# A change to a kernel

A Trainium2 kernel in Tile. Each change is traced through the code before it is run; then its result is given, and at the end why.

## The inputs

From the reference program:

~~~python
D_MODEL = 2048
BATCH = 1
SEQ = 256
DEPTH = 1
PLE_DIM = 256
ATTN_HEADS = 8
ATTN_HEAD_DIM = 128
ATTN_BLOCK = 128
MLSTM_HEADS = 4
MLSTM_QK_DIM = 128
MLSTM_V_DIM = 256
MLSTM_CHUNK = 64
CONV_WIDTH = 4
ATTN_WIDTH = ATTN_HEADS * ATTN_HEAD_DIM
MLSTM_QK_WIDTH = MLSTM_HEADS * MLSTM_QK_DIM
MLSTM_WIDTH = MLSTM_HEADS * MLSTM_V_DIM
MIX_WIDTH = ATTN_WIDTH + MLSTM_WIDTH
D_FF = -(-8 * D_MODEL // (3 * 256)) * 256
IN_WIDTHS = (ATTN_WIDTH, ATTN_WIDTH, ATTN_WIDTH, ATTN_HEADS,
             MLSTM_QK_WIDTH, MLSTM_QK_WIDTH, MLSTM_WIDTH, MLSTM_HEADS, MLSTM_HEADS, MLSTM_WIDTH)
IN_COLS = sum(IN_WIDTHS)
EPS = 1e-6
kernel_name = 'fox_mlstm_parallel_hybrid_block'
_first_inputs = setup_inputs
_narrow_inputs = setup_inputs
~~~

The reference program's inputs, by name, type and shape:

~~~text
x: float32 [1, 256, 2048]
p: float32 [1, 1, 256, 256]
w_norm_mix: float32 [1, 2048]
w_in: float32 [1, 2048, 6160]
fox_f_bias: float32 [1, 8]
q_norm_w: float32 [1, 128]
k_norm_w: float32 [1, 128]
mlstm_conv_w: float32 [1, 4, 1024]
mlstm_conv_b: float32 [1, 1024]
mlstm_i_bias: float32 [1, 4]
mlstm_f_bias: float32 [1, 4]
mlstm_out_norm_w: float32 [1, 1024]
w_out: float32 [1, 2048, 2048]
w_norm_ffn: float32 [1, 2048]
w_ffn_gate: float32 [1, 2048, 5632]
w_ffn_up: float32 [1, 2048, 5632]
w_ffn_down: float32 [1, 5632, 2048]
w_norm_ple: float32 [1, 2048]
w_ple_gate: float32 [1, 2048, 2048]
w_ple_proj: float32 [1, 256, 2048]
w_ple_post_norm: float32 [1, 2048]
~~~

## The kernel

This version passes the check below.

~~~python
from contextlib import ExitStack, contextmanager
import concourse.bass as bass
import concourse.tile as tile
from concourse import mybir
from concourse.masks import make_identity
F32 = mybir.dt.float32
F32R = mybir.dt.float32r
BF16 = mybir.dt.bfloat16
I32 = mybir.dt.int32
AF = mybir.ActivationFunctionType
ALU = mybir.AluOpType
AX = mybir.AxisListType
P = 128
EPS = 1e-6
NEG = -1e30
def block_kernel(ctx, tc, x, p, w_norm_mix, w_in, fox_f_bias, q_norm_w, k_norm_w, conv_w, conv_b,
                 i_bias, f_bias, out_norm_w, w_out, w_norm_ffn, w_gate, w_up, w_down, w_norm_ple,
                 w_ple_gate, w_ple_proj, w_ple_post, out):
    nc = tc.nc
    x, p, out = x[0], p[0, 0], out[0]
    w_in, w_out, w_gate, w_up, w_down = w_in[0], w_out[0], w_gate[0], w_up[0], w_down[0]
    w_ple_gate, w_ple_proj = w_ple_gate[0], w_ple_proj[0]
    D = x.shape[1]
    DFF = w_gate.shape[1]
    KD = D // P
    const = ctx.enter_context(tc.tile_pool(name="const", bufs=1))
    res = ctx.enter_context(tc.tile_pool(name="res", bufs=1))
    act = ctx.enter_context(tc.tile_pool(name="act", bufs=8))
    wpool = ctx.enter_context(tc.tile_pool(name="wpool", bufs=4))
    small = ctx.enter_context(tc.tile_pool(name="small", bufs=2))
    ps = ctx.enter_context(tc.tile_pool(name="ps", bufs=2, space=bass.MemoryType.PSUM))
    ident = const.tile([P, P], F32, name="ident")
    make_identity(nc, ident)
    rows_a = const.tile([16, P], F32, name="rows_a")
    nc.sync.dma_start(out=rows_a, in_=w_norm_mix[0].rearrange("(a c) -> a c", c=P))
    warm = const.tile([P, 1], F32, name="warm")
    nc.vector.memset(warm, 0.0)
    nc.scalar.activation(warm, warm, AF.Copy)
    xres = res.tile([P, 2, D], F32, name="xres")
    x_v = x.rearrange("(b p) k -> p b k", p=P)
    def load_x(c0, c1):
        nc.sync.dma_start(out=xres[:, :, c0:c1], in_=x_v[:, :, c0:c1])
    rows_b = const.tile([82, P], F32, name="rows_b")
    def load_rows_b():
        r0 = 0
        for src in (w_norm_ffn[0], w_norm_ple[0], out_norm_w[0], conv_w[0].rearrange("t c -> (t c)"), conv_b[0],
                    q_norm_w[0], k_norm_w[0]):
            nr = src.shape[0] // P
            nc.gpsimd.dma_start(out=rows_b[r0:r0 + nr, :], in_=src.rearrange("(a c) -> a c", c=P))
            r0 += nr
    gb = const.tile([P, 16], F32, name="gb")
    nc.gpsimd.dma_start(out=gb[:, 0:8], in_=fox_f_bias[0].partition_broadcast(P))
    nc.gpsimd.dma_start(out=gb[:, 8:12], in_=f_bias[0].partition_broadcast(P))
    nc.gpsimd.dma_start(out=gb[:, 12:16], in_=i_bias[0].partition_broadcast(P))
    vec_a = const.tile([P, 16], F32, name="vec_a")
    vec_b = const.tile([P, 82], F32, name="vec_b")
    def load_vec(rows, vec, n):
        t = ps.tile([P, 512], F32, name="tr")
        nc.tensor.transpose(t[:, 0:n], rows, ident[0:n, 0:n])
        nc.vector.tensor_copy(vec, t[:, 0:n])
    v_ffn, v_ple, v_on, v_cw, v_cb = 0, 16, 32, 40, 72
    v_q, v_k = 80, 81
    @contextmanager
    def in_order(engines):
        traced = nc.cur_bb.bb.instructions
        start = len(traced)
        yield
        last = {}
        for ins in list(traced[start:]):
            if ins.engine in engines:
                if ins.engine in last:
                    tc.add_manual_dep(ins, last[ins.engine].name,
                                      mybir.DependencyInfo(mybir.DependencyClass.NoSync, mybir.DependencyReason.DATA),
                                      reason="in_order")
                last[ins.engine] = ins
    def rsqrt(y, ss, scale, shape):
        v = small.tile(shape, F32, name="rs_v")
        t = small.tile(shape, F32, name="rs_t")
        nc.vector.tensor_scalar(v, ss, scale, EPS, ALU.mult, ALU.add)
        nc.vector.tensor_scalar(t.bitcast(I32), v.bitcast(I32), 1, None, ALU.logical_shift_right)
        nc.vector.tensor_scalar(y.bitcast(I32), t.bitcast(I32), -1, 0x5f3759df, ALU.mult, ALU.add)
        for _ in range(3):
            nc.vector.tensor_tensor(t, y, y, op=ALU.mult)
            nc.vector.scalar_tensor_tensor(t, v, -0.5, t, op0=ALU.mult, op1=ALU.mult)
            nc.vector.scalar_tensor_tensor(y, t, 1.5, y, op0=ALU.add, op1=ALU.mult)
    def sumsq(dst, src):
        sq = small.tile([P, 512], BF16, name="sq")
        n = src.shape[-1]
        nc.scalar.activation(sq[:, 0:n], src, AF.Square, accum_out=dst)
    def new_act():
        return (act.tile([P, 4, 256], F32R, name="act_h"), act.tile([P, 4, 256], F32R, name="act_l"))
    def split(dst, k, nk, src, scale=None):
        hi, lo = dst[0][:, k:k + nk, :], dst[1][:, k:k + nk, :]
        if scale is None:
            nc.scalar.copy(hi, src)
            nc.vector.tensor_tensor(lo, src, hi.bitcast(F32), op=ALU.subtract)
        else:
            nc.scalar.activation(hi, src, AF.Copy, scale=scale)
            nc.vector.scalar_tensor_tensor(lo, src, scale, hi.bitcast(F32), op0=ALU.mult, op1=ALU.subtract)
    bg = []
    class Task:
        def __init__(self, steps, after=()):
            self.steps, self.after, self.done = steps, after, False
            bg.append(self)
    def advance(width):
        for t in list(bg):
            if width and all(a.done for a in t.after):
                width -= 1
                if next(t.steps, bg) is bg:
                    t.done = True
                    bg.remove(t)
    def finish():
        while bg:
            advance(2)
    def transpose_in(dst, srcs, k0, scales):
        n = len(scales)
        for j0 in range(0, n, 2):
            if j0:
                yield
            t = ps.tile([P, 2, 256], F32, name="tr")
            for j in range(2):
                for b in range(2):
                    nc.tensor.transpose(t[:, j, b * P:(b + 1) * P], srcs(b, j0 + j), ident)
            if scales[j0] is None:
                split(dst, k0 + j0, 2, t)
            else:
                for j in range(2):
                    split(dst, k0 + j0 + j, 1, t[:, j:j + 1, :], scales[j0 + j])
    def transpose_by_blocks(dst, tmp, srcs, scales):
        for b in range(2):
            src = srcs(b).rearrange("p (k c) -> p k c", c=P)
            for i in range(4):
                yield
                for j in range(4):
                    nc.vector.transpose(tmp[32 * j:32 * j + 32, :, b * P + 32 * i:b * P + 32 * i + 32],
                                        src[32 * i:32 * i + 32, :, 32 * j:32 * j + 32])
        for k in range(0, 4, 2):
            yield
            if scales[k] is None:
                split(dst, k, 2, tmp[:, k:k + 2, :])
            else:
                for j in (k, k + 1):
                    split(dst, j, 1, tmp[:, j:j + 1, :], scales[j])
    def linear(w, acts, c0, n, pieces=None, before=None, load=None, width=2):
        po = [ps.tile([P, 512], F32, name=f"acc{b}") for b in range(2)]
        total = w.shape[0] // P
        if pieces is None:
            step = 1024 // n if n < 512 else 2
            pieces = [(k, min(step, total - k)) for k in range(0, total, step)]
        count = 0
        for kt, nk in pieces:
            if before is None:
                advance(width)
            def piece(name, dt):
                return wpool.tile([P, 1024], dt, name=name)[:, 0:nk * n].rearrange("p (k n) -> p k n", k=nk)
            if load is not None:
                load(kt)
            wr = piece("wr", F32)
            nc.sync.dma_start(out=wr, in_=w[kt * P:(kt + nk) * P, c0:c0 + n].rearrange("(k p) n -> p k n", p=P))
            wh, wl = piece("wh", F32R), piece("wl", F32R)
            nc.scalar.copy(wh, wr)
            nc.vector.tensor_tensor(wl, wr, wh.bitcast(F32), op=ALU.subtract)
            if before is not None:
                before(kt, nk)
            for j in range(nk):
                ah, al = acts[(kt + j) // 4]
                kk = (kt + j) % 4
                count += 1
                for b in range(2):
                    s = slice(b * P, (b + 1) * P)
                    nc.tensor.matmul(po[b][:, 0:n], ah[:, kk, s], wh[:, j, :], start=count == 1, stop=False)
                    nc.tensor.matmul(po[b][:, 0:n], ah[:, kk, s], wl[:, j, :], start=False, stop=False)
                    nc.tensor.matmul(po[b][:, 0:n], al[:, kk, s], wh[:, j, :], start=False, stop=count == total)
        return [t[:, 0:n] for t in po]
    with tc.tile_pool(name="mixp", bufs=1) as mp:
        acts_x = [new_act() for _ in range(4)]
        qs_w = const.tile([P, 1], F32, name="qs_w")
        ss_x = const.tile([P, 2, 4], F32, name="ss_x")
        rstd1 = const.tile([P, 2], F32, name="rstd1")
        x_cols = {0: 0, 1: 256, **{k: 256 + k * 128 for k in range(2, KD - 2, 2)}}
        def x_cols_at(kt):
            if kt in x_cols:
                load_x(x_cols[kt], x_cols[kt] + 256)
        x_pairs = iter(range(0, KD, 2))
        def x_pair():
            k = next(x_pairs, None)
            if k is not None:
                for _ in transpose_in(acts_x[k // 4], lambda b, j: xres[:, b, (k + j) * P:(k + j + 1) * P], k % 4,
                                      [vec_a[:, k + j:k + j + 1] for j in range(2)]):
                    pass
        def x_piece(kt, nk):
            if kt != 1:
                x_pair()
        def x_stats():
            for c in range(4):
                for b in range(2):
                    sumsq(ss_x[:, b, c:c + 1], xres[:, b, c * 512:(c + 1) * 512])
            ssr = small.tile([P, 2], F32, name="ssr")
            nc.vector.tensor_reduce(ssr, ss_x, axis=AX.X, op=ALU.add)
            rsqrt(rstd1, ssr, 1.0 / D, [P, 2])
        tasks = {}
        def params():
            load_rows_b()
            yield
            yield
            load_vec(rows_b, vec_b, 82)
            nc.vector.tensor_scalar(qs_w, vec_b[:, v_q:v_q + 1], float(P) ** -0.5, None, ALU.mult)
        def qk_norm(s, dT, vec):
            ss = small.tile([P, 2, 4], F32, name="ss_qk")
            rr = small.tile([P, 2, 4], F32, name="r_qk")
            for b in range(2):
                for h in range(4):
                    sumsq(ss[:, b, h:h + 1], s[:, b, h * P:(h + 1) * P])
                yield
            rsqrt(rr, ss, 1.0 / P, [P, 2, 4])
            for b in range(2):
                yield
                sv = s[:, b, :].rearrange("p (h d) -> p h d", d=P)
                nc.vector.tensor_tensor(sv, sv, rr[:, b, :].unsqueeze(2).broadcast_to([P, 4, P]), op=ALU.mult)
            for j0 in range(0, 4, 2):
                yield
                t = ps.tile([P, 2, 256], F32, name="tr")
                for j in range(2):
                    for b in range(2):
                        nc.tensor.transpose(t[:, j, b * P:(b + 1) * P], s[:, b, (j0 + j) * P:(j0 + j + 1) * P], ident)
                nc.scalar.activation(dT[:, j0:j0 + 2, :], t, AF.Copy, scale=vec)
        def qk_proj(c0, which, before=None):
            first = [(0, 1), (1, 1)] + [(k, 2) for k in range(2, KD, 2)]
            if before is None:
                po = linear(w_in, acts_x, c0, 512)
            else:
                with in_order((mybir.EngineType.Activation, mybir.EngineType.DVE)):
                    load_vec(rows_a, vec_a, 16)
                    po = linear(w_in, acts_x, c0, 512, before=before, load=x_cols_at, pieces=first)
                    x_stats()
                tasks["params"] = Task(params())
            s = mp.tile([P, 2, 512], F32, name="qs", bufs=2)
            for b in range(2):
                nc.scalar.activation(s[:, b, :], po[b], AF.Copy, scale=rstd1[:, b:b + 1])
            dT = mp.tile([P, 4, 256], F32, name="qkT", bufs=4)
            return dT, Task(qk_norm(s, dT, qs_w if which == "q" else vec_b[:, v_k:v_k + 1]), [tasks["params"]])
        q0 = qk_proj(0, "q", x_piece)
        k0 = qk_proj(1024, "k")
        sA = mp.tile([P, 2, 1032], F32, name="m8", bufs=3)
        sB = mp.tile([P, 2, 1032], F32, name="sB")
        for c in range(3):
            po = linear(w_in, acts_x, 3072 + c * 344, 344)
            for b in range(2):
                nc.scalar.activation(sA[:, b, c * 344:(c + 1) * 344], po[b], AF.Copy, scale=rstd1[:, b:b + 1])
        u = mp.tile([P, 8, 259], F32, name="m8", bufs=3)
        cv = mp.tile([P, 8, 256], F32, name="m8", bufs=3)
        nc.gpsimd.memset(u[:, :, 0:3], 0.0)
        def conv(j0):
            t = ps.tile([P, 2, 256], F32, name="tr")
            for j in range(2):
                for b in range(2):
                    a0 = 8 + (j0 + j) * P
                    nc.tensor.transpose(t[:, j, b * P:(b + 1) * P], sA[:, b, a0:a0 + P], ident)
            nc.scalar.copy(u[:, j0:j0 + 2, 3:259], t)
            for ch in (j0, j0 + 1):
                for tap in range(4):
                    yield
                    if tap == 0:
                        nc.vector.tensor_scalar(cv[:, ch, :], u[:, ch, 0:256], vec_b[:, v_cw + ch:v_cw + ch + 1],
                                                vec_b[:, v_cb + ch:v_cb + ch + 1], ALU.mult, ALU.add)
                    else:
                        k = v_cw + tap * 8 + ch
                        nc.vector.scalar_tensor_tensor(cv[:, ch, :], u[:, ch, tap:tap + 256], vec_b[:, k:k + 1],
                                                       cv[:, ch, :], op0=ALU.mult, op1=ALU.add)
            nc.scalar.activation(u[:, j0:j0 + 2, 0:256], cv[:, j0:j0 + 2, :], AF.Sigmoid)
            yield
            nc.vector.scalar_tensor_tensor(cv[:, j0:j0 + 2, :], u[:, j0:j0 + 2, 0:256],
                                           float(P) ** -0.5 if j0 < 4 else 1.0, cv[:, j0:j0 + 2, :],
                                           op0=ALU.mult, op1=ALU.mult)
        convs = [Task(conv(j0), [tasks["params"]]) for j0 in range(0, 8, 2)]
        for c in range(3):
            po = linear(w_in, acts_x, 4104 + c * 344, 344)
            for b in range(2):
                nc.scalar.activation(sB[:, b, c * 344:(c + 1) * 344], po[b], AF.Copy, scale=rstd1[:, b:b + 1])
        ones = mp.tile([P, P], F32, name="ones")
        Ut = mp.tile([P, P], F32, name="Ut")
        Uc = mp.tile([P, P], F32, name="Uc")
        Un = mp.tile([P, P], F32, name="Un")
        Ch = mp.tile([P, P], F32, name="Ch")
        sel = mp.tile([44, 12, P], F32R, name="sel")
        identb = mp.tile([P, P], BF16, name="identb")
        maskb = mp.tile([P, P], BF16, name="maskb")
        nc.gpsimd.memset(ones, 1.0)
        nc.gpsimd.affine_select(out=Ut, in_=ones, compare_op=ALU.is_ge, fill=0.0, base=0, pattern=[[1, P]],
                                channel_multiplier=-1)
        nc.gpsimd.memset(Ch, -1.0)
        nc.gpsimd.affine_select(out=Ch, in_=Ch, compare_op=ALU.is_ge, fill=0.0, base=63, pattern=[[0, P]],
                                channel_multiplier=-1)
        nc.gpsimd.tensor_tensor(out=Uc, in0=Ut, in1=Ch, op=ALU.add)
        nc.gpsimd.tensor_tensor(out=Un, in0=Ut, in1=ones, op=ALU.subtract)
        nc.gpsimd.memset(maskb, 0.0)
        nc.gpsimd.affine_select(out=maskb, in_=maskb, compare_op=ALU.is_ge, fill=NEG, base=0, pattern=[[-1, P]],
                                channel_multiplier=1)
        make_identity(nc, identb)
        sel0 = mp.tile([44, 12], F32, name="sel0")
        nc.gpsimd.memset(sel0, 0.0)
        for base in (0, -32):
            nc.gpsimd.affine_select(out=sel0, in_=sel0, compare_op=ALU.not_equal, fill=1.0, base=base,
                                    pattern=[[-1, 12]], channel_multiplier=1)
        nc.gpsimd.tensor_copy(sel, sel0.unsqueeze(2).broadcast_to([44, 12, P]))
        z, iz, za, zs, zt, nl = (mp.tile([P, 2, 12], F32, name=n) for n in ("z", "iz", "za", "zs", "zt", "nl"))
        R = mp.tile([44, 384], F32R, name="R")
        ncT = mp.tile([P, 2, 4], F32, name="ncT")
        nBT = mp.tile([P, 2, 4], F32, name="nBT")
        nc.gpsimd.memset(iz, 0.0)
        nc.gpsimd.memset(R.bitcast(F32), 0.0)
        def gates():
            for b in range(2):
                nc.vector.tensor_tensor(z[:, b, 0:8], sA[:, b, 0:8], gb[:, 0:8], op=ALU.add)
                nc.vector.tensor_tensor(z[:, b, 8:12], sB[:, b, 1028:1032], gb[:, 8:12], op=ALU.add)
                nc.vector.tensor_tensor(iz[:, b, 8:12], sB[:, b, 1024:1028], gb[:, 12:16], op=ALU.add)
            nc.vector.scalar_tensor_tensor(za, z, -1.0, z, op0=ALU.mult, op1=ALU.max)
            nc.scalar.activation(za, za, AF.Exp, scale=-1.0)
            yield
            nc.vector.tensor_scalar(zt, za, 2.0, None, ALU.add)
            nc.vector.reciprocal(zt, zt)
            nc.vector.tensor_tensor(zs, za, zt, op=ALU.mult)
            nc.vector.tensor_tensor(za, zs, zs, op=ALU.mult)
            nc.vector.tensor_scalar(zt, za, 1.0 / 15, None, ALU.mult)
            yield
            for d in (13, 11, 9, 7, 5, 3):
                nc.vector.scalar_tensor_tensor(zt, zt, 1.0 / d, za, op0=ALU.add, op1=ALU.mult)
            nc.vector.scalar_tensor_tensor(zs, zt, 1.0, zs, op0=ALU.add, op1=ALU.mult)
            nc.vector.tensor_scalar(zt, z, -1.0, 0.0, ALU.mult, ALU.max)
            nc.vector.scalar_tensor_tensor(nl, zs, 2.0, zt, op0=ALU.mult, op1=ALU.add)
            yield
            pr = ps.tile([P, 512], F32, name="tr")
            for c0, terms in ((0, ((nl, 0, Uc), (iz, 0, ident))),
                              (128, ((nl, 0, Un), (nl, 1, Ch), (iz, 0, ident))),
                              (256, ((nl, 1, Uc), (iz, 1, ident)))):
                for i, (a, b, m) in enumerate(terms):
                    nc.tensor.matmul(pr[0:12, c0:c0 + P], a[:, b, :], m, start=i == 0, stop=i == len(terms) - 1)
            nc.scalar.copy(R[0:12, :], pr[0:12, 0:384])
            nc.vector.tensor_tensor(R[32:44, :], pr[0:12, 0:384], R[0:12, :].bitcast(F32), op=ALU.subtract)
            yield
            pt = ps.tile([P, 512], F32, name="tr")
            for b in range(2):
                nc.tensor.matmul(pt[:, b * 4:b * 4 + 4], Uc, nl[:, b, 8:12], start=True, stop=True)
            nc.tensor.matmul(pt[:, 8:12], Ut, nl[:, 0, 8:12], start=True, stop=True)
            nc.tensor.matmul(pt[:, 12:16], ones, nl[:, 0, 8:12], start=True, stop=False)
            nc.tensor.matmul(pt[:, 12:16], Ut, nl[:, 1, 8:12], start=False, stop=True)
            nc.vector.tensor_copy(ncT, pt[:, 0:8].rearrange("p (b h) -> p b h", b=2))
            nc.vector.tensor_copy(nBT, pt[:, 8:16].rearrange("p (b h) -> p b h", b=2))
        gates_done = Task(gates())
        NK = (P, 2 * P)
        def bias_mms(t, b, h, start):
            r0 = 0 if b == 0 else 128
            nc.tensor.matmul(t[:, b, 0:NK[b]], sel[:, h, :], R[:, r0:r0 + NK[b]], start=start, stop=False)
            nc.tensor.matmul(t[:, b, b * P:(b + 1) * P], identb, maskb, start=False, stop=True)
        def transpose_probs(src):
            t = ps.tile([P, 512], F32, name="tr")
            nc.tensor.transpose(t[:, 0:128], src[:, 0, 0:P], ident)
            nc.tensor.transpose(t[:, 128:256], src[:, 1, 0:P], ident)
            nc.tensor.transpose(t[:, 256:384], src[:, 1, P:2 * P], ident)
            d = mp.tile([P, 384], F32, name="probT", bufs=2)
            nc.scalar.copy(d, t[:, 0:384])
            return d
        ssh = mp.tile([P, 2, 4], F32, name="ssh")
        rh = mp.tile([P, 2, 4], F32, name="rh")
        def mlstm(h):
            pD = ps.tile([P, 2, 256], F32, name="sc")
            for b in range(2):
                bias_mms(pD, b, 8 + h, True)
            pS = ps.tile([P, 2, 256], F32, name="sc")
            for b in range(2):
                nc.tensor.matmul(pS[:, b, 0:NK[b]], cv[:, h, b * P:(b + 1) * P], cv[:, 4 + h, 0:NK[b]], start=True, stop=True)
            mx = small.tile([P, 2], F32, name="mx")
            eb = small.tile([P, 2], F32, name="eb")
            em = small.tile([P, 2], F32, name="em")
            den = small.tile([P, 2], F32, name="den")
            for b in range(2):
                nc.vector.tensor_reduce(mx[:, b:b + 1], pD[:, b, 0:NK[b]], axis=AX.X, op=ALU.max)
            nc.vector.tensor_tensor(mx, mx, ncT[:, :, h], op=ALU.subtract)
            nc.vector.scalar_tensor_tensor(mx, nBT[:, :, h], -1.0, mx, op0=ALU.mult, op1=ALU.max)
            nc.vector.scalar_tensor_tensor(eb, ncT[:, :, h], -1.0, mx, op0=ALU.mult, op1=ALU.subtract)
            nc.scalar.activation(em, mx, AF.Exp, scale=-1.0)
            W = mp.tile([P, 2, 256], F32, name="prob", bufs=2)
            for b in range(2):
                nc.scalar.activation(W[:, b, 0:NK[b]], pD[:, b, 0:NK[b]], AF.Exp, bias=eb[:, b:b + 1])
                nc.vector.scalar_tensor_tensor(W[:, b, 0:NK[b]], pS[:, b, 0:NK[b]], 1.0, W[:, b, 0:NK[b]],
                                               op0=ALU.mult, op1=ALU.mult, accum_out=den[:, b:b + 1])
            nc.vector.scalar_tensor_tensor(den, den, -1.0, den, op0=ALU.mult, op1=ALU.max)
            nc.vector.tensor_tensor(den, den, em, op=ALU.max)
            nc.vector.reciprocal(den, den)
            yield
            WT = transpose_probs(W)
            yield
            ph = ps.tile([P, 2, 256], F32, name="tr")
            vs = slice(h * 256, (h + 1) * 256)
            nc.tensor.matmul(ph[:, 0, :], WT[:, 0:128], sB[:, 0, vs], start=True, stop=True)
            nc.tensor.matmul(ph[:, 1, :], WT[:, 128:256], sB[:, 0, vs], start=True, stop=False)
            nc.tensor.matmul(ph[:, 1, :], WT[:, 256:384], sB[:, 1, vs], start=False, stop=True)
            for b in range(2):
                nc.scalar.activation(hm[:, b, vs], ph[:, b, :], AF.Copy, scale=den[:, b:b + 1])
                sumsq(ssh[:, b, h:h + 1], hm[:, b, vs])
        hm = mp.tile([P, 2, 1024], F32, name="m8", bufs=3)
        def hm_norm():
            rsqrt(rh, ssh, 1.0 / 256, [P, 2, 4])
            yield
        heads = [Task(mlstm(h), [gates_done] + convs) for h in range(4)]
        hm_done = Task(hm_norm(), heads)
        acts_m = [None] * 4
        def attn(h, qT, kT, v):
            t = ps.tile([P, 2, 256], F32, name="sc")
            for b in range(2):
                nc.tensor.matmul(t[:, b, 0:NK[b]], qT[:, h % 4, b * P:(b + 1) * P], kT[:, h % 4, 0:NK[b]], start=True,
                                 stop=False)
                bias_mms(t, b, h, False)
            nm = small.tile([P, 2], F32, name="nm")
            rsum = small.tile([P, 2], F32, name="rsum")
            pb = mp.tile([P, 2, 256], F32, name="prob", bufs=2)
            for b in range(2):
                nc.vector.tensor_reduce(nm[:, b:b + 1], t[:, b, 0:NK[b]], axis=AX.X, op=ALU.max, negate=True)
                nc.scalar.activation(pb[:, b, 0:NK[b]], t[:, b, 0:NK[b]], AF.Exp, bias=nm[:, b:b + 1],
                                     accum_out=rsum[:, b:b + 1])
            nc.vector.reciprocal(rsum, rsum)
            for b in range(2):
                nc.vector.tensor_scalar(pb[:, b, 0:NK[b]], pb[:, b, 0:NK[b]], rsum[:, b:b + 1], None, ALU.mult)
            yield
            pT = transpose_probs(pb)
            yield
            o = ps.tile([P, 1, 256], F32, name="tr")
            vs = slice((h % 4) * P, (h % 4 + 1) * P)
            nc.tensor.matmul(o[:, 0, :], v[:, 0, vs], pT[:, 0:256], start=True, stop=False)
            nc.tensor.matmul(o[:, 0, 128:256], v[:, 1, vs], pT[:, 256:384], start=False, stop=True)
            split(acts_m[h // 4], h % 4, 1, o)
        for half in range(2):
            (qT, q_done), (kT, k_done) = (qk_proj(512, "q"), qk_proj(1536, "k")) if half else (q0, k0)
            po = linear(w_in, acts_x, 2048 + half * 512, 512)
            v = mp.tile([P, 2, 512], F32, name="v", bufs=2)
            for b in range(2):
                nc.scalar.activation(v[:, b, :], po[b], AF.Copy, scale=rstd1[:, b:b + 1])
            acts_m[half] = new_act()
            for h in range(4):
                Task(attn(half * 4 + h, qT, kT, v), [q_done, k_done, gates_done])
        sg = mp.tile([P, 2, 1024], F32, name="m8", bufs=3)
        def gated(c, po):
            for b in range(2):
                nc.scalar.activation(sg[:, b, c * 512:(c + 1) * 512], po[b], AF.Sigmoid, scale=rstd1[:, b:b + 1])
            for b in range(2):
                for h in (2 * c, 2 * c + 1):
                    vs = slice(h * 256, (h + 1) * 256)
                    nc.vector.scalar_tensor_tensor(sg[:, b, vs], hm[:, b, vs], rh[:, b, h:h + 1], sg[:, b, vs],
                                                   op0=ALU.mult, op1=ALU.mult)
            yield
            yield from transpose_in(acts_m[2 + c], lambda b, j: sg[:, b, c * 512 + j * P:c * 512 + (j + 1) * P], 0,
                                    [vec_b[:, v_on + c * 4 + j:v_on + c * 4 + j + 1] for j in range(4)])
        for c in range(2):
            po = linear(w_in, acts_x, 5136 + c * 512, 512)
            acts_m[2 + c] = new_act()
            if c:
                finish()
            Task(gated(c, po), [hm_done])
        def residual(w, acts, voff, name, pieces=None, tmp_pool=None):
            ss = const.tile([P, 2, 4], F32, name="ss_" + name)
            rstd = const.tile([P, 2], F32, name="rstd_" + name)
            def after(c, dst):
                scales = [vec_b[:, voff + c * 4 + j:voff + c * 4 + j + 1] for j in range(4)]
                if tmp_pool is None:
                    yield
                    yield from transpose_in(dst, lambda b, j: xres[:, b, c * 512 + j * P:c * 512 + (j + 1) * P], 0, scales)
                else:
                    tmp = tmp_pool.tile([P, 4, 256], F32, name="gT", bufs=2)
                    yield from transpose_by_blocks(dst, tmp, lambda b: xres[:, b, c * 512:(c + 1) * 512], scales)
                for b in range(2):
                    sumsq(ss[:, b, c:c + 1], xres[:, b, c * 512:(c + 1) * 512])
                if c == 3:
                    ssr = small.tile([P, 2], F32, name="ssr")
                    nc.vector.tensor_reduce(ssr, ss, axis=AX.X, op=ALU.add)
                    rsqrt(rstd, ssr, 1.0 / D, [P, 2])
            nxt = []
            for c in range(4):
                cs = slice(c * 512, (c + 1) * 512)
                po = linear(w, acts, c * 512, 512, pieces=pieces, width=1 if tmp_pool else 2)
                for b in range(2):
                    nc.vector.tensor_tensor(xres[:, b, cs], po[b], xres[:, b, cs], op=ALU.add)
                nxt.append(new_act())
                Task(after(c, nxt[c]))
            return nxt, rstd
        acts_h, rstd2 = residual(w_out, acts_m, v_ffn, "ffn")
    NG = DFF // 512
    with tc.tile_pool(name="ffnp", bufs=1) as fp:
        acts_g = []
        def after_up(dst, gg):
            tmp = fp.tile([P, 4, 256], F32, name="gT", bufs=2)
            yield from transpose_by_blocks(dst, tmp, lambda b: gg[b], [None] * 4)
        for c in range(NG):
            pg = linear(w_gate, acts_h, c * 512, 512, width=1)
            gg = [None, None]
            for b in range(2):
                gg[b] = fp.tile([P, 512], F32, name=f"gg{b}", bufs=2)
                r = rstd2[:, b:b + 1]
                nc.scalar.activation(gg[b], pg[b], AF.Sigmoid, scale=r)
                nc.vector.scalar_tensor_tensor(gg[b], pg[b], r, gg[b], op0=ALU.mult, op1=ALU.mult)
            pu = linear(w_up, acts_h, c * 512, 512, width=1)
            for b in range(2):
                nc.vector.scalar_tensor_tensor(gg[b], pu[b], rstd2[:, b:b + 1], gg[b], op0=ALU.mult, op1=ALU.mult)
            if c < 4:
                acts_g.append(new_act())
            else:
                acts_g.append((fp.tile([P, 4, 256], F32R, name=f"gh{c}"), fp.tile([P, 4, 256], F32R, name=f"gl{c}")))
            Task(after_up(acts_g[c], gg))
        p_sb = fp.tile([P, 512], F32, name="gg0", bufs=2).rearrange("p (b k) -> p b k", b=2)
        nc.sync.dma_start(out=p_sb, in_=p.rearrange("(b p) k -> p b k", p=P))
        acts_p = (fp.tile([P, 2, 256], F32R, name="ph"), fp.tile([P, 2, 256], F32R, name="pl"))
        for _ in transpose_in(acts_p, lambda b, j: p_sb[:, b, j * P:(j + 1) * P], 0, [None] * 2):
            pass
        e = []
        def e_norm():
            ss_e = const.tile([P, 2, 4], F32, name="ss_e")
            rstd_e = const.tile([P, 2], F32, name="rstd_e")
            for c in range(4):
                for b in range(2):
                    sumsq(ss_e[:, b, c:c + 1], e[c][:, b, :])
                yield
            ssr = small.tile([P, 2], F32, name="ssr")
            nc.vector.tensor_reduce(ssr, ss_e, axis=AX.X, op=ALU.add)
            rsqrt(rstd_e, ssr, 1.0 / D, [P, 2])
            for c in range(4):
                cs = slice(c * 512, (c + 1) * 512)
                wpost = fp.tile([P, 512], F32, name="wpost")
                nc.sync.dma_start(out=wpost, in_=w_ple_post[0, cs].partition_broadcast(P))
                for b in range(2):
                    yield
                    nc.vector.scalar_tensor_tensor(e[c][:, b, :], e[c][:, b, :], rstd_e[:, b:b + 1], wpost,
                                                   op0=ALU.mult, op1=ALU.mult)
        def e_chunks():
            for c in range(4):
                po = linear(w_ple_proj, [acts_p], c * 512, 512)
                e.append(act.tile([P, 2, 512], F32, name="act_h"))
                for b in range(2):
                    nc.scalar.copy(e[c][:, b, :], po[b])
            Task(e_norm())
        order = [(k, 2) for k in list(range(16, 4 * NG, 2)) + list(range(0, 16, 2))]
        acts_h3, rstd3 = residual(w_down, acts_g, v_ple, "ple", pieces=order, tmp_pool=fp)
        e_chunks()
        out_v = out.rearrange("(b p) n -> p b n", p=P)
        for c0, n in ((0, 512), (512, 512), (1024, 512), (1536, 256), (1792, 256)):
            cs = slice(c0, c0 + n)
            po = linear(w_ple_gate, acts_h3, c0, n)
            for b in range(2):
                g = fp.tile([P, 512], F32, name=f"gg{b}", bufs=2)[:, 0:n]
                nc.scalar.activation(g, po[b], AF.Sigmoid, scale=rstd3[:, b:b + 1])
                nc.vector.tensor_tensor(g, g, e[c0 // 512][:, b, c0 % 512:c0 % 512 + n], op=ALU.mult)
                nc.vector.tensor_tensor(g, g, xres[:, b, cs], op=ALU.add)
                (nc.scalar if b else nc.sync).dma_start(out=out_v[:, b, cs], in_=g)
_INS = ['x', 'p', 'w_norm_mix', 'w_in', 'fox_f_bias', 'q_norm_w', 'k_norm_w', 'mlstm_conv_w', 'mlstm_conv_b',
        'mlstm_i_bias', 'mlstm_f_bias', 'mlstm_out_norm_w', 'w_out', 'w_norm_ffn', 'w_ffn_gate', 'w_ffn_up',
        'w_ffn_down', 'w_norm_ple', 'w_ple_gate', 'w_ple_proj', 'w_ple_post_norm']
_OUTS = [((1, 256, 2048), 'float32')]
def kernel(**inputs):
    import numpy as _np
    import concourse.bacc as _bacc
    import concourse.tile as _tile
    from concourse import mybir as _mybir
    from concourse.bass_utils import run_bass_kernel_spmd as _run
    nc = _bacc.Bacc("TRN2", target_bir_lowering=False, num_devices=1, dynamic_dma_scratch_size=2048)
    arrays, args = {}, []
    for name in _INS:
        a = _np.ascontiguousarray(inputs[name])
        arrays[f"in_{name}_dram"] = a
        args.append(nc.dram_tensor(f"in_{name}_dram", a.shape, _mybir.dt.from_np(a.dtype), kind="ExternalInput").ap())
    for i, (shape, dtype) in enumerate(_OUTS):
        dt = _mybir.dt.from_np(_np.dtype(dtype))
        args.append(nc.dram_tensor(f"out_{i}_dram", shape, dt, kind="ExternalOutput").ap())
    with _tile.TileContext(nc) as tc, ExitStack() as ctx:
        block_kernel(ctx, tc, *args)
    r = _run(nc, [arrays], core_ids=[0])
    return r.results[0]["out_0_dram"]
~~~

## The check

Each version is built for the chip and then run in the instruction-level simulator with its race detector on. The run must end, and the outputs must be finite and agree with the reference within bounds. A version can fail by a data race, a semaphore race, a deadlock, NaN or inf, wrong values, a read of memory that it has not written, or a refusal by the build. The simulator fills memory that was never written with NaN and refuses most reads of bytes that still belong to an earlier tile. Tile gives a tile its slot at its first write; tiles of one tag take their slots in the order in which the code first writes them, while other ready work may be reordered; a deadlock over slots is found when the kernel is built.

## Change 1, to the kernel above

~~~diff
--- before.py
+++ after.py
@@ -27,6 +27,7 @@
     res = ctx.enter_context(tc.tile_pool(name="res", bufs=1))
     act = ctx.enter_context(tc.tile_pool(name="act", bufs=8))
     wpool = ctx.enter_context(tc.tile_pool(name="wpool", bufs=4))
+    quads = ctx.enter_context(tc.tile_pool(name="quads", bufs=2))
     small = ctx.enter_context(tc.tile_pool(name="small", bufs=2))
     ps = ctx.enter_context(tc.tile_pool(name="ps", bufs=2, space=bass.MemoryType.PSUM))
     ident = const.tile([P, P], F32, name="ident")
@@ -46,12 +47,11 @@
         for src in (w_norm_ffn[0], w_norm_ple[0], out_norm_w[0], conv_w[0].rearrange("t c -> (t c)"), conv_b[0],
                     q_norm_w[0], k_norm_w[0]):
             nr = src.shape[0] // P
-            nc.gpsimd.dma_start(out=rows_b[r0:r0 + nr, :], in_=src.rearrange("(a c) -> a c", c=P))
+            nc.sync.dma_start(out=rows_b[r0:r0 + nr, :], in_=src.rearrange("(a c) -> a c", c=P))
             r0 += nr
+        for c0, src in ((0, fox_f_bias[0]), (8, f_bias[0]), (12, i_bias[0])):
+            nc.sync.dma_start(out=gb[:, c0:c0 + src.shape[0]], in_=src.partition_broadcast(P))
     gb = const.tile([P, 16], F32, name="gb")
-    nc.gpsimd.dma_start(out=gb[:, 0:8], in_=fox_f_bias[0].partition_broadcast(P))
-    nc.gpsimd.dma_start(out=gb[:, 8:12], in_=f_bias[0].partition_broadcast(P))
-    nc.gpsimd.dma_start(out=gb[:, 12:16], in_=i_bias[0].partition_broadcast(P))
     vec_a = const.tile([P, 16], F32, name="vec_a")
     vec_b = const.tile([P, 82], F32, name="vec_b")
     def load_vec(rows, vec, n):
@@ -126,14 +126,18 @@
             else:
                 for j in range(2):
                     split(dst, k0 + j0 + j, 1, t[:, j:j + 1, :], scales[j0 + j])
-    def transpose_by_blocks(dst, tmp, srcs, scales):
+    def block_transpose(dst, srcs):
         for b in range(2):
             src = srcs(b).rearrange("p (k c) -> p k c", c=P)
             for i in range(4):
                 yield
                 for j in range(4):
-                    nc.vector.transpose(tmp[32 * j:32 * j + 32, :, b * P + 32 * i:b * P + 32 * i + 32],
+                    nc.vector.transpose(dst[32 * j:32 * j + 32, :, b * P + 32 * i:b * P + 32 * i + 32],
                                         src[32 * i:32 * i + 32, :, 32 * j:32 * j + 32])
+    def scratch():
+        return quads.tile([P, 4, 256], F32, name="quad")
+    def split_by_blocks(dst, tmp, srcs, scales):
+        yield from block_transpose(tmp, srcs)
         for k in range(0, 4, 2):
             yield
             if scales[k] is None:
@@ -205,6 +209,8 @@
             yield
             load_vec(rows_b, vec_b, 82)
             nc.vector.tensor_scalar(qs_w, vec_b[:, v_q:v_q + 1], float(P) ** -0.5, None, ALU.mult)
+        def quad(name, bufs):
+            return mp.tile([P, 4, 256], F32, name=name, bufs=bufs)
         def qk_norm(s, dT, vec):
             ss = small.tile([P, 2, 4], F32, name="ss_qk")
             rr = small.tile([P, 2, 4], F32, name="r_qk")
@@ -217,13 +223,9 @@
                 yield
                 sv = s[:, b, :].rearrange("p (h d) -> p h d", d=P)
                 nc.vector.tensor_tensor(sv, sv, rr[:, b, :].unsqueeze(2).broadcast_to([P, 4, P]), op=ALU.mult)
-            for j0 in range(0, 4, 2):
-                yield
-                t = ps.tile([P, 2, 256], F32, name="tr")
-                for j in range(2):
-                    for b in range(2):
-                        nc.tensor.transpose(t[:, j, b * P:(b + 1) * P], s[:, b, (j0 + j) * P:(j0 + j + 1) * P], ident)
-                nc.scalar.activation(dT[:, j0:j0 + 2, :], t, AF.Copy, scale=vec)
+            yield from block_transpose(dT, lambda b: s[:, b, :])
+            yield
+            nc.scalar.activation(dT, dT, AF.Copy, scale=vec)
         def qk_proj(c0, which, before=None):
             first = [(0, 1), (1, 1)] + [(k, 2) for k in range(2, KD, 2)]
             if before is None:
@@ -234,10 +236,10 @@
                     po = linear(w_in, acts_x, c0, 512, before=before, load=x_cols_at, pieces=first)
                     x_stats()
                 tasks["params"] = Task(params())
-            s = mp.tile([P, 2, 512], F32, name="qs", bufs=2)
+            s = quad("qs", 2).rearrange("p (b k) t -> p b (k t)", b=2)
             for b in range(2):
                 nc.scalar.activation(s[:, b, :], po[b], AF.Copy, scale=rstd1[:, b:b + 1])
-            dT = mp.tile([P, 4, 256], F32, name="qkT", bufs=4)
+            dT = quad("qkT", 4)
             return dT, Task(qk_norm(s, dT, qs_w if which == "q" else vec_b[:, v_k:v_k + 1]), [tasks["params"]])
         q0 = qk_proj(0, "q", x_piece)
         k0 = qk_proj(1024, "k")
@@ -251,13 +253,8 @@
         cv = mp.tile([P, 8, 256], F32, name="m8", bufs=3)
         nc.gpsimd.memset(u[:, :, 0:3], 0.0)
         def conv(j0):
-            t = ps.tile([P, 2, 256], F32, name="tr")
-            for j in range(2):
-                for b in range(2):
-                    a0 = 8 + (j0 + j) * P
-                    nc.tensor.transpose(t[:, j, b * P:(b + 1) * P], sA[:, b, a0:a0 + P], ident)
-            nc.scalar.copy(u[:, j0:j0 + 2, 3:259], t)
-            for ch in (j0, j0 + 1):
+            yield from block_transpose(u[:, j0:j0 + 4, 3:259], lambda b: sA[:, b, 8 + j0 * P:8 + (j0 + 4) * P])
+            for ch in range(j0, j0 + 4):
                 for tap in range(4):
                     yield
                     if tap == 0:
@@ -267,12 +264,13 @@
                         k = v_cw + tap * 8 + ch
                         nc.vector.scalar_tensor_tensor(cv[:, ch, :], u[:, ch, tap:tap + 256], vec_b[:, k:k + 1],
                                                        cv[:, ch, :], op0=ALU.mult, op1=ALU.add)
-            nc.scalar.activation(u[:, j0:j0 + 2, 0:256], cv[:, j0:j0 + 2, :], AF.Sigmoid)
-            yield
-            nc.vector.scalar_tensor_tensor(cv[:, j0:j0 + 2, :], u[:, j0:j0 + 2, 0:256],
-                                           float(P) ** -0.5 if j0 < 4 else 1.0, cv[:, j0:j0 + 2, :],
+            yield
+            nc.scalar.activation(u[:, j0:j0 + 4, 0:256], cv[:, j0:j0 + 4, :], AF.Sigmoid)
+            yield
+            nc.vector.scalar_tensor_tensor(cv[:, j0:j0 + 4, :], u[:, j0:j0 + 4, 0:256],
+                                           float(P) ** -0.5 if j0 < 4 else 1.0, cv[:, j0:j0 + 4, :],
                                            op0=ALU.mult, op1=ALU.mult)
-        convs = [Task(conv(j0), [tasks["params"]]) for j0 in range(0, 8, 2)]
+        convs = [Task(conv(j0), [tasks["params"]]) for j0 in (0, 4)]
         for c in range(3):
             po = linear(w_in, acts_x, 4104 + c * 344, 344)
             for b in range(2):
@@ -282,7 +280,7 @@
         Uc = mp.tile([P, P], F32, name="Uc")
         Un = mp.tile([P, P], F32, name="Un")
         Ch = mp.tile([P, P], F32, name="Ch")
-        sel = mp.tile([44, 12, P], F32R, name="sel")
+        sel = mp.tile([44, 12], F32R, name="sel")
         identb = mp.tile([P, P], BF16, name="identb")
         maskb = mp.tile([P, P], BF16, name="maskb")
         nc.gpsimd.memset(ones, 1.0)
@@ -302,7 +300,7 @@
         for base in (0, -32):
             nc.gpsimd.affine_select(out=sel0, in_=sel0, compare_op=ALU.not_equal, fill=1.0, base=base,
                                     pattern=[[-1, 12]], channel_multiplier=1)
-        nc.gpsimd.tensor_copy(sel, sel0.unsqueeze(2).broadcast_to([44, 12, P]))
+        nc.gpsimd.tensor_copy(sel, sel0)
         z, iz, za, zs, zt, nl = (mp.tile([P, 2, 12], F32, name=n) for n in ("z", "iz", "za", "zs", "zt", "nl"))
         R = mp.tile([44, 384], F32R, name="R")
         ncT = mp.tile([P, 2, 4], F32, name="ncT")
@@ -350,7 +348,7 @@
         NK = (P, 2 * P)
         def bias_mms(t, b, h, start):
             r0 = 0 if b == 0 else 128
-            nc.tensor.matmul(t[:, b, 0:NK[b]], sel[:, h, :], R[:, r0:r0 + NK[b]], start=start, stop=False)
+            nc.tensor.matmul(t[:, b, 0:NK[b]], sel[:, h:h + 1].broadcast_to([44, P]), R[:, r0:r0 + NK[b]], start=start, stop=False)
             nc.tensor.matmul(t[:, b, b * P:(b + 1) * P], identb, maskb, start=False, stop=True)
         def transpose_probs(src):
             t = ps.tile([P, 512], F32, name="tr")
@@ -447,26 +445,20 @@
                     vs = slice(h * 256, (h + 1) * 256)
                     nc.vector.scalar_tensor_tensor(sg[:, b, vs], hm[:, b, vs], rh[:, b, h:h + 1], sg[:, b, vs],
                                                    op0=ALU.mult, op1=ALU.mult)
-            yield
-            yield from transpose_in(acts_m[2 + c], lambda b, j: sg[:, b, c * 512 + j * P:c * 512 + (j + 1) * P], 0,
-                                    [vec_b[:, v_on + c * 4 + j:v_on + c * 4 + j + 1] for j in range(4)])
+            yield from split_by_blocks(acts_m[2 + c], scratch(), lambda b: sg[:, b, c * 512:(c + 1) * 512],
+                                       [vec_b[:, v_on + c * 4 + j:v_on + c * 4 + j + 1] for j in range(4)])
         for c in range(2):
             po = linear(w_in, acts_x, 5136 + c * 512, 512)
             acts_m[2 + c] = new_act()
             if c:
                 finish()
             Task(gated(c, po), [hm_done])
-        def residual(w, acts, voff, name, pieces=None, tmp_pool=None):
+        def residual(w, acts, voff, name, pieces=None, tmp=None):
             ss = const.tile([P, 2, 4], F32, name="ss_" + name)
             rstd = const.tile([P, 2], F32, name="rstd_" + name)
             def after(c, dst):
                 scales = [vec_b[:, voff + c * 4 + j:voff + c * 4 + j + 1] for j in range(4)]
-                if tmp_pool is None:
-                    yield
-                    yield from transpose_in(dst, lambda b, j: xres[:, b, c * 512 + j * P:c * 512 + (j + 1) * P], 0, scales)
-                else:
-                    tmp = tmp_pool.tile([P, 4, 256], F32, name="gT", bufs=2)
-                    yield from transpose_by_blocks(dst, tmp, lambda b: xres[:, b, c * 512:(c + 1) * 512], scales)
+                yield from split_by_blocks(dst, tmp(), lambda b: xres[:, b, c * 512:(c + 1) * 512], scales)
                 for b in range(2):
                     sumsq(ss[:, b, c:c + 1], xres[:, b, c * 512:(c + 1) * 512])
                 if c == 3:
@@ -476,19 +468,18 @@
             nxt = []
             for c in range(4):
                 cs = slice(c * 512, (c + 1) * 512)
-                po = linear(w, acts, c * 512, 512, pieces=pieces, width=1 if tmp_pool else 2)
+                po = linear(w, acts, c * 512, 512, pieces=pieces, width=1 if pieces else 2)
                 for b in range(2):
                     nc.vector.tensor_tensor(xres[:, b, cs], po[b], xres[:, b, cs], op=ALU.add)
                 nxt.append(new_act())
                 Task(after(c, nxt[c]))
             return nxt, rstd
-        acts_h, rstd2 = residual(w_out, acts_m, v_ffn, "ffn")
+        acts_h, rstd2 = residual(w_out, acts_m, v_ffn, "ffn", tmp=scratch)
     NG = DFF // 512
     with tc.tile_pool(name="ffnp", bufs=1) as fp:
         acts_g = []
         def after_up(dst, gg):
-            tmp = fp.tile([P, 4, 256], F32, name="gT", bufs=2)
-            yield from transpose_by_blocks(dst, tmp, lambda b: gg[b], [None] * 4)
+            yield from split_by_blocks(dst, scratch(), lambda b: gg[b], [None] * 4)
         for c in range(NG):
             pg = linear(w_gate, acts_h, c * 512, 512, width=1)
             gg = [None, None]
@@ -537,7 +528,7 @@
                     nc.scalar.copy(e[c][:, b, :], po[b])
             Task(e_norm())
         order = [(k, 2) for k in list(range(16, 4 * NG, 2)) + list(range(0, 16, 2))]
-        acts_h3, rstd3 = residual(w_down, acts_g, v_ple, "ple", pieces=order, tmp_pool=fp)
+        acts_h3, rstd3 = residual(w_down, acts_g, v_ple, "ple", pieces=order, tmp=scratch)
         e_chunks()
         out_v = out.rearrange("(b p) n -> p b n", p=P)
         for c0, n in ((0, 512), (512, 512), (1024, 512), (1536, 256), (1792, 256)):
~~~

### Trace

1. The diff, hunk by hunk.
- Pool `quads`, bufs=2, is added. Its one tag `quad` is [P,4,256] F32, 4096 bytes per slot.
- The `rows_b` and `gb` loads move from the gpsimd queue to the sync queue, with `gb` inside `load_rows_b`.
- `transpose_by_blocks` becomes `block_transpose` plus `split_by_blocks`; `scratch()` gives a `quad` tile.
- `qk_norm`: the PE transposes through PSUM tag `tr` become 32x32 vector transposes into `dT`, then an in-place scale. `qs` and `qkT` come from `quad(name, bufs)`.
- `conv`: four tasks of two channels become two tasks of four, with vector transposes straight into `u[..., 3:259]`.
- `sel` shrinks from [44,12,P] to [44,12]; the matmul reads it with a broadcast.
- `gated`, `residual.after` and `after_up` all use `split_by_blocks` with `scratch()`. The `gT` tag goes away.

2. Space. The `mixp` phase is the tight one, so it is summed in bytes.
- `xres` 16384, `act` 8·2·4096 = 65536, `wpool` 4·3·4096 = 49152, const about 2100, small about 2500.
- `mp` before: qs 8192, qkT 16384, m8 3·8288 = 24864, sB 8256, five 512s 2560, sel 6144, identb and maskb 512, sel0 48, gates 576, R 1536, ncT and nBT 64, prob 4096, probT 3072, ssh and rh 64, v 8192; together 84560.
- Old total: about 220232. Change: −6144 + 48 + 8192 = +2096, giving about 222328.
- The Trainium skill gives 224 KiB per partition. Less the 2048 of `dynamic_dma_scratch_size`, 227328 remain. It fits by about 5000 bytes.

3. Loads. Does `gb` get its bytes before `gates` reads it? `load_rows_b()` is the first step of `params`. The convs wait for `params`, and `gates` is created after them in `bg`. With `if next(t.steps, bg) is bg` run in list order, `params` issues its first step in the `k0` linear, far ahead of `gates`. The slices 0:8, 8:12, 12:16 match source widths 8, 4, 4. The name `gb` is bound before `params` runs. The sync queue is a legal issuer for a plain copy.

4. Index check of `block_transpose`. `dst[32j+r, k, b*128+32i+c] = src[32i+c, k, 32j+r]` holds for every j and i, which is the full transpose for each k. For `qk_norm`, `dT` holds head k with the head dimension on partitions, so `scale=vec` per partition is right. All eight (b, i) steps write `dT` whole before the scale. For `conv`, `sA[:, b, 8+j0*128 : 8+(j0+4)*128]` is 512 columns, giving k of 4, and the destination is 4 by 256 at offset 3. The pad columns 0:3 come from the memset. SBUF-to-SBUF, 32-block vector transposes match the skill's description of that path.

5. `conv` overwrites `u[:, j0:j0+4, 0:256]` with the sigmoid. Does a later tap still read it? All taps of channels j0..j0+3 are emitted before that activation, and the other task touches only channels 4..7. The sets are disjoint.

6. `sel[:, h:h+1].broadcast_to([44, P])` as stationary operand: [44,128] with step 0 on the free dimension; partitions step one row. The values equal those formerly stored in `sel[:, h, :]`. The output is still [128, NK].

7. Slots of `qs`. The third `qs` is written in half 1. `q0`'s norm now takes 14 calls rather than 7. Between lie the `k0` linear (8 pieces), three sA linears (24), three sB linears (24) and more. `q0` and `k0` therefore emit all their reads first, and no slot cycle appears.

8. Next question: tasks are advanced by pieces of `linear`, and each consumer expects its activations to have been emitted already. Has the number of steps changed where the consumer follows closely? Take `gated(1)`, created just before `residual(w_out, ...)`. No `finish()` follows it: the one in `if c: finish()` precedes `Task(gated(1))` and empties `bg`, including `gated(0)`. So on entry to `residual` only `gated(1)` is in `bg`.

9. Old count. The old `gated` needed three calls: `sg`, then `transpose_in` j0=0, then j0=2. New count: `block_transpose` has 2·4 = 8 yields, each before its group, and `split_by_blocks` has two more.
- Call 1: `sg` work, `scratch()`, stop at yield 1.
- Call 2: transposes b=0, i=0.
- Call 5: transposes b=0, i=3.
- Call 9: transposes b=1, i=3, stop at the k=0 yield.
- Call 10: splits for k=0, writing `acts_m[3]` indices 0 and 1.
- Call 11: splits for k=2, writing indices 2 and 3.

10. The consumer. `w_out` has 2048 rows, so total = 16, n = 512, step = 2, pieces kt = 0, 2, ..., 14. Each piece runs `advance(width)` once before its matmuls. One `advance(2)` with one task in `bg` makes one `next` call, since the `for t in list(bg)` loop visits it once.
- kt=0: call 1. kt=6: call 4, matmuls read `acts_m[0]` and `acts_m[1]` tiles, written long before.
- kt=8: call 5, reading `acts_m[2]`, complete through `finish()`.
- kt=12: call 7, which has done only b=1, i=1. Here `ah, al = acts[(kt + j) // 4]` is `acts_m[3]`, kk=0.
- kt=14: call 8, kk=2 and 3.

The matmul at kt=12 is emitted after call 7, but the only writer of these bytes, `split`, is emitted at call 10. `acts_m[3]` is a fresh `new_act()` and nothing else writes it.

11. Could scheduling rescue this? Dependencies come from the traced access history, so a read traced before the write takes no edge from it; the write would instead follow the read. The tile is given its slot at its first write, so the reads at kt=12 and kt=14 concern a tile with no contents at all. It is the eighth pair of `act`, so it would not even hold an older tile's data. The fault does not depend on timing.

12. The same shortfall recurs. `after(3)` of the "ffn" residual also needs 11 calls, while `w_gate`'s first linear, at width 1, makes at most 7 before reading `acts_h[3]` at kt=12. `rstd2` is written only in the last call, yet is read as `r = rstd2[:, b:b + 1]` after 8. By contrast, for "ple" the four pieces of `e_chunks` come first: 4 + 7 = 11 calls before kt=12, enough. `acts_g[10]` is read at the 13th piece of `order`, also enough. The gap is thus confined to the two places that formerly used `transpose_in`.

13. Weighing. Space, indices, loads, the broadcast operand and slot order close. The certain fault is the read of `acts_m[3]` in `w_out`'s first column block before any write of it is issued; the unwritten `acts_h[3]` and `rstd2` follow later. The printed lines do not show whether the builder itself objects to a tile read before its first write; by nature it is a read of unwritten memory. The forecast is failure of that kind, with a build-time stop the lesser possibility.

Verdict before the run: it reads memory that it has not written, or goes out of bounds (chance of passing: 4 in 100).

### Result

The version read memory that it had not written, or went out of bounds.

~~~text
RuntimeError: Attempt to read data for sbuf tensor act_h_3212 (id: 532) accessed memory that's uninitialized
~~~

## Why change 1 failed

Another version passed the same check. Against the failing version (the hunks that bear on the fault; 2 others are left out):

~~~diff
--- before.py
+++ after.py
@@ -102,16 +102,16 @@
         def __init__(self, steps, after=()):
             self.steps, self.after, self.done = steps, after, False
             bg.append(self)
-    def advance(width):
-        for t in list(bg):
-            if width and all(a.done for a in t.after):
-                width -= 1
-                if next(t.steps, bg) is bg:
-                    t.done = True
-                    bg.remove(t)
-    def finish():
-        while bg:
-            advance(2)
+        def step(self):
+            if next(self.steps, bg) is bg:
+                self.done = True
+                bg.remove(self)
+    def advance(count):
+        while count and bg:
+            for t in [t for t in bg if all(a.done for a in t.after)][:count]:
+                t.step()
+                count -= 1
+    made_by = {}
     def transpose_in(dst, srcs, k0, scales):
         n = len(scales)
         for j0 in range(0, n, 2):
@@ -168,6 +168,8 @@
                 before(kt, nk)
             for j in range(nk):
                 ah, al = acts[(kt + j) // 4]
+                while id(ah) in made_by and not made_by[id(ah)].done:
+                    advance(2)
                 kk = (kt + j) % 4
                 count += 1
                 for b in range(2):
@@ -450,9 +452,7 @@
         for c in range(2):
             po = linear(w_in, acts_x, 5136 + c * 512, 512)
             acts_m[2 + c] = new_act()
-            if c:
-                finish()
-            Task(gated(c, po), [hm_done])
+            made_by[id(acts_m[2 + c][0])] = Task(gated(c, po), [hm_done])
         def residual(w, acts, voff, name, pieces=None, tmp=None):
             ss = const.tile([P, 2, 4], F32, name="ss_" + name)
             rstd = const.tile([P, 2], F32, name="rstd_" + name)
@@ -472,7 +472,7 @@
                 for b in range(2):
                     nc.vector.tensor_tensor(xres[:, b, cs], po[b], xres[:, b, cs], op=ALU.add)
                 nxt.append(new_act())
-                Task(after(c, nxt[c]))
+                made_by[id(nxt[c][0])] = Task(after(c, nxt[c]))
             return nxt, rstd
         acts_h, rstd2 = residual(w_out, acts_m, v_ffn, "ffn", tmp=scratch)
     NG = DFF // 512
~~~

Emission order in the Python code decides this. `gated(1)` is the only task in `bg` when `residual(w_out, ...)` starts, because `finish()` ran just before it was created. With `split_by_blocks` it needs 11 calls: eight transpose groups in calls 2 to 9, the two `split` steps in calls 10 and 11. Old `advance(2)` visits a lone task once per piece, so the piece at `kt=12` comes after only seven calls. Its matmuls read `acts_m[3]`, which only `split` writes, so they are traced before any write. In the earlier passing kernel `transpose_in` made `gated` three calls long, finished at `kt=4`. The message names only an `act_h` tile; `acts_m[3]`, the first such read in code order, is the likely one.

The repair's `while id(ah) in made_by and not made_by[id(ah)].done: advance(2)`, with `made_by` set for `gated`, emits the producer before its reader. The new `advance` also spends its whole count on a lone task. This is a cure: the write now precedes the read in the trace.

A chip would be harmed (not run): in the code, no write precedes the matmul, so it would take whatever bytes the slot held.

The trace in hindsight. The forecast was right. Steps 9 and 10 decided it: 11 calls needed, seven made at `kt=12`. Recounted: 8 + 2 yields in `split_by_blocks`, eight pieces in `w_out`, the space sum of 222328 against 227328, 14 calls for `qk_norm`, and `acts_g[10]` first read at the 13th piece of `order`. Step 12's second fault, `acts_h[3]` and `rstd2` in the first `w_gate` linear, is real in the code but reached by no run; the passing version lacks it, since its loop finishes `after(3)`, which writes `rstd2` too, before the `kt=12` matmuls. The result settles step 13's doubt: the message is a read of uninitialized memory in an SBUF tensor, not a refusal by the build.

To carry over. When a background generator gains yields, recount its calls against the `advance` calls made before the first consumer of its output, especially for the last task created before a linear that reads it.
